# A change to a kernel

A Trainium2 kernel in raw Bass. Each change is traced through the code before it is run; then its result is given, and at the end why.

## The inputs

From the reference program:

~~~python
D_MODEL = 1024
BATCH = 1
SEQ = 512
DEPTH = 1
MEM_LEN = 256
RMS_EPS = 1e-6
RW_HEADS = 8
RW_HEAD_DIM = 64
RW_WIDTH = RW_HEADS * RW_HEAD_DIM
DECAY_LORA = 64
AAA_LORA = 64
LNX_EPS = 64e-5
L2_EPS = 1e-12
SW_HEADS = 8
SW_KV_HEADS = 2
SW_GROUP = SW_HEADS // SW_KV_HEADS
SW_HEAD_DIM = 64
SW_WIDTH = SW_HEADS * SW_HEAD_DIM
SW_KV_WIDTH = SW_KV_HEADS * SW_HEAD_DIM
WINDOW = 128
BLOCK = 128
ROPE_THETA = 10000.0
NEG_INF = -1e30
X_HEADS = 4
X_HEAD_DIM = 128
X_WIDTH = X_HEADS * X_HEAD_DIM
N_BRANCHES = 3
IN_SPLITS = (RW_WIDTH, RW_WIDTH, RW_WIDTH, DECAY_LORA, AAA_LORA, RW_WIDTH,
             SW_WIDTH, SW_KV_WIDTH, SW_KV_WIDTH, SW_WIDTH,
             X_WIDTH, X_WIDTH,
             N_BRANCHES * D_MODEL)
IN_WIDTH = sum(IN_SPLITS)
N_MEM = 256
A_HEADS = 8
HEAD_DIM = 64
A_WIDTH = A_HEADS * HEAD_DIM
IDX_HEADS = 4
IDX_DIM = 64
TOPK_MAX = 256
Q_BLOCK = 128
B_GROUPS = 8
B_WIDTH = D_MODEL - A_WIDTH
CONV_B_WIDTH = 31
MIX_WIDTH = A_WIDTH + B_WIDTH
D_FF = 2816
def setup_inputs(seed=0):
    out = dict(first_inputs(seed))
    for name, value in second_inputs(seed + 1).items():
        if name != "x":
            out[name + "_2"] = value
    return out
def setup_inputs(seed=0):
    import zlib
    import numpy as np
    out = dict(_drawn_inputs(seed))
    spreads = {}
    factors = {'mem_norm_g': 8.0,
     'w2': 3.443,
     'a0': 2.819,
     'k_k': 3.345,
     'lnx_g': 2.698,
     'lnx_b': 8.0,
     'q_norm_g': 8.0,
     'k_norm_g': 8.0,
     'sinks': 8.0,
     'xq_norm_g': 8.0,
     'xk_norm_g': 8.0,
     'norm_mix_g_2': 3.431,
     'conv_b_b_2': 3.574,
     'ln_b_g_2': 5.698,
     'ln_b_b_2': 7.142,
     'norm_cross_g_2': 8.0,
     'norm_mem_g_2': 8.0,
     'norm_ffn_g_2': 3.988,
     'ffn_conv_b_2': 6.032,
     'norm_final_g_2': 2.952}
    for name, (base, spread) in spreads.items():
        noise = np.random.default_rng([zlib.crc32(name.encode()), seed]).standard_normal(out[name].shape)
        drawn = base * np.exp(spread * noise) if base else spread * noise
        out[name] = __import__('jax').numpy.asarray(drawn.astype(out[name].dtype))
    for name, factor in factors.items():
        out[name] = (out[name] * factor).astype(out[name].dtype)
    return out
~~~

## The kernel

This version passes the check below. Parts that the changes do not touch are left out, as marked.

~~~python
import math
from contextlib import ExitStack
import numpy as np
import concourse.bass as bass
from concourse import mybir
P = 128
T = 512
NT = T // P
D = 1024
KD = D // P
M = 256
HD = 64
# ... lines 13 to 19 left out
PB = 8
MASKED = -1e30
# ... lines 22 to 26 left out
COLS = {}
# ... lines 28 to 34 left out
    COLS[_name] = (sum(n for _, n in COLS.values()), _n)
NCOLS = sum(n for _, n in COLS.values())
# ... lines 37 to 43 left out
def constants():
# ... lines 45 to 49 left out
    row, col = i[:, None], i[None, :]
# ... lines 51 to 85 left out
    after = np.where(col > row, MASKED, 0.0)
# ... lines 87 to 90 left out
class Signal:
    def __init__(self, sem):
        self.sem, self.n = sem, 0
    def inc(self, ins):
        ins.then_inc(self.sem, 1)
        self.n += 1
def build(nc, xt, memt, mem2t, weights, cols_d, cst_d, wa2_d, pos_d, pos2_d, out_d):
# ... lines 98 to 103 left out
    with ExitStack() as ctx:
# ... lines 105 to 112 left out
        cols = sb("cols", [P, NCOLS])
# ... lines 114 to 131 left out
        ya, yb, yc = take(4, T), take(4, T), take(4, T)
# ... lines 133 to 138 left out
        memq = mem.rearrange("p a b -> p (a b)").rearrange("p (a b) -> p a b", a=4)
# ... lines 140 to 142 left out
        skd, sv = take(2, T), take(NT, P)
        SP, PT = take(4, T), take(2, T)
# ... lines 145 to 173 left out
        mix = take(8, T)
        q2, qi, kd, kid = take(4, T), take(2, T), take(T), take(T)
        vwi = take(NT, 68)
# ... lines 177 to 211 left out
        def col(name, i=0, n=1, of=cols):
            o, m = COLS[name]
            assert i + n <= m
            return of[:, o + i:o + i + n]
        def con(name, i=0, n=P):
            o, m = CST[name]
            return cst[:, o + i * n:o + (i + 1) * n]
        def tok(t, n=P):
            return slice(t * n, (t + 1) * n)
# ... lines 221 to 226 left out
        v_done, v_read = signal("vbank_done"), signal("vbank_read")
        a_done, a_read = signal("abank_done"), signal("abank_read")
        o_done, o_read = signal("obank_done"), signal("obank_read")
# ... lines 230 to 238 left out
        bias_ready, exp_done, p_ready, pt_ready = (signal(n) for n in ("bias_ready", "exp_done", "p_ready", "pt_ready"))
# ... lines 240 to 253 left out
        operand_ready, sum_done, sum_read, qc_ready = (signal(n) for n in (
# ... lines 255 to 296 left out
        CROSSKV = [(who, n or KD) for who, n in stage_groups("cross kv", "conv norm")]
# ... lines 298 to 308 left out
        for first in (FRONT + 5 * KD, FRONT + 6 * KD, FRONT + 4 * KD, FRONT + 7 * KD, *range(GLU, GLU + 4 * KD, KD),
                      *range(FRONT, FRONT + 4 * KD, KD), *range(GLU + 4 * KD, GLU + 8 * KD, KD)):
# ... lines 311 to 321 left out
        CHUNKS = []
# ... lines 323 to 329 left out
        for first in (GLU - 64, OUT2 + 32, OUT2 + 32 + 64):
# ... lines 331 to 335 left out
        for p in range(NPANEL):
            ids = source[p * PB:(p + 1) * PB]
            parts = [0] + [b for b in range(1, PB) if ids[b] != ids[b - 1] + 1 or ids[b] % PB == 0] + [PB]
# ... lines 339 to 342 left out
        for g, (_, n) in enumerate(groups):
# ... lines 344 to 351 left out
        for m, (_, a, b, at) in enumerate(CHUNKS):
            if (at + 4 * (b - a)) % PB == 0:
                last_user[at // PB] = chunk_end(m)
        def group_panel(g):
            return sum(n for _, n in groups[:g]) // PB
# ... lines 357 to 364 left out
            return bank[4:8] if n % 2 == 0 else bank[0:4]
        def halves_of(a):
            return a[:, 0:HT], a[:, HT:T]
# ... lines 368 to 385 stand in the diff
            for hd in range(4):
                for j in range(2):
                    score = [[(xq[:, hd, tok(2 * j + u_)], km[:, hd, :])] for u_ in range(2)]
                    pv = [(lambda o: o[:, 0:2 * P],
                           [(vm[:, s, tok(hd)], lambda pt, s=s: pt[:, 2 * s * P:2 * (s + 1) * P]) for s in range(2)])]
                    dst = yc[:, hd, tok(j, 2 * P)]
                    jobs.append((M, P ** -0.5, score, None, None, pv, lambda o: o[:, 0:2 * P], dst, dst))
            return jobs
        def sparse_jobs():
            jobs = []
# ... lines 396 to 411 stand in the diff
            for hd in range(4):
                for j in range(2):
                    score = [[(qc[:, 2 * hd + c, tok(2 * j + u_)], k2[:, 2 * hd + c, :]) for c in range(2)] for u_ in range(2)]
                    pv = [(lambda o, c=c: o[:, 2 * c * P:2 * (c + 1) * P],
                           [(v2[:, s, tok(2 * hd + c)], lambda pt, s=s: pt[:, 2 * s * P:2 * (s + 1) * P]) for s in range(2)])
                          for c in range(2)]
                    jobs.append((M, (2 * P) ** -0.5, score, None, None, pv,
# ... lines 419 to 427 stand in the diff
        SPLIT = 14
        POOL_TAPS = TAPS - 1 + SPLIT - 1
        def even_fills(i):
            return 1, 1, 1
        def sparse_fills(i):
            return (1, 1, 1) if i % 2 == 0 else (1, 0, 1)
        def issued(fills, i):
            return sum(sum(fills(k)) for k in range(i + 1))
        block = ctx.enter_context(nc.Block())
        @block.tensor
        def _(pe):
            mm = nc.tensor.matmul
            bufs = {"att": (SP, PT), "sq": kk, "lo": sq}
            def slot(i):
                return bufs["lo"][:, i, :] if i < 4 else bufs["sq"][:, i - 4, :]
# ... lines 443 to 552 left out
            def other_rows(last):
                pe_rows.inc(last)
                pe.wait_ge(pe_rows.sem, pe_rows.n)
            rings = {"v": (2, v_done, v_read), "a": (4, a_done, a_read), "o": (6, o_done, o_read)}
            def take_bank(kind):
                b0, done, read = rings[kind]
                n = state[kind]
                state[kind] += 1
                if n >= 2:
                    pe.wait_ge(read.sem, n - 1)
                return bank[b0 + n % 2]
            def take_pair(kind):
                _, _, read = rings[kind]
# ... lines 566 to 570 left out
            def norm_sums(ones, norms, tiles, n=T, first=0):
                for i in range(norms):
                    o = take_bank("a")
                    for c in range(tiles):
                        state["sq"] += 1
                        pe.wait_ge(sq_ready.sem, state["sq"])
                        s = slot(first + i * tiles + c)
                        last = mm(o[:, 0:n], ones, s[:, 0:n], start=c == 0, stop=c == tiles - 1)
                    a_done.inc(last)
            def norm_total():
                state["total"] += 1
                pe.wait_ge(total_ready.sem, state["total"])
                single("a", con("ones"), slot(0))
            def single(kind, lhsT, rhs, n=T):
# ... lines 585 to 606 stand in the diff
                        att["p"] += 1
                        pe.wait_ge(p_ready.sem, att["p"])
                        o = take_bank("a")
                        pbuf = bufs["att"][0][:, (att["p"] - 1) % 4]
                        for s in range(nk // P):
                            for u_ in range(U):
                                last = nc.tensor.transpose(o[:, (U * s + u_) * P:(U * s + u_ + 1) * P],
# ... lines 614 to 632 stand in the diff
                for n in range(2):
                    for c in range(KD):
                        if g == 0 and n == 0:
                            next_h()
                        last = mm(o[:, n * M:(n + 1) * M], weight(), memg[:, c, :], start=c == 0, stop=c == KD - 1)
                        if g == 1 and n == 1 and c < KD - 1:
                            h_used.inc(last)
# ... lines 640 to 644 left out
            single("a", con("ones"), mem_squares[:, 0, :], M)
            memory_keys(1)
            for n in range(4):
                for _ in dense_tokens_pairs(memg, 2, normed=n == 0):
# ... lines 649 to 652 left out
            work = stream([hs] * 12)
# ... lines 654 to 656 left out
            norm_sums(con("ones"), 2, 1)
            fill(work, 2 + 4)
            norm_sums(con("ones"), 2, 1, first=2)
            fill(work, 3 * 4)
            fill(work, 2 * 4 + 3)
            pe.wait_ge(cst_in.sem, 16)
            norm_sums(con("head_ones"), 2, 1)
            fill(work, 1 + 4 + 3)
            norm_sums(con("head_ones"), 2, 1, first=2)
            finish(work)
            work = dense_tokens_pairs(h, NT)
            fill(work, 4)
            norm_sums(con("head_ones"), 1, 1, first=4)
            finish(work)
            dense(h)
            work = stream([hs] * 20)
            pe.wait_ge(norm_applied.sem, 2 + 4 + 4)
            def decay_sums(i):
                pe.wait_ge(lora_ready.sem, 1)
                single("a", wa2[0:64, tok(i)], lwa[0:64, :])
                single("a", wa2[64:128, tok(i)], lwa[64:128, :])
# ... lines 678 to 697 stand in the diff
            gates_from = state["o"]
            n_ml = n_xx = 0
            pe.wait_ge(head_done.sem, 4)
            for t in range(NT):
                for hb in range(2):
                    it = 2 * t + hb
                    heads = [(4 * hb + j, (4 * hb + j) // 2, 64 * (j % 2)) for j in range(4)]
                    def gram(o, slot_, lhs, rhs):
                        done = []
                        for j, (hd, i, p0) in enumerate(heads):
                            at = (2 * slot_ + j // 2) * P
                            done.append(mm(o[:, j % 2, at:at + P], lhs[p0:p0 + 64, i, tok(t)], rhs[p0:p0 + 64, i, tok(t)],
                                           start=True, stop=True))
                        return done[2:]
                    def chunk_gram(o, slot_, lhs, rhs):
                        done = []
                        for j, (hd, i, p0) in enumerate(heads):
                            at = (2 * slot_ + j // 2) * C
                            for c in range(2):
                                cols_ = tok(2 * t + c, C)
                                last = mm(o[64 * c:64 * c + 64, j % 2, at:at + C], lhs[p0:p0 + 64, i, cols_], rhs[p0:p0 + 64, i, cols_],
# ... lines 719 to 721 left out
                    def chunk_products(o, lhs, rhs, n=C):
                        for j in range(4):
                            for c in range(2):
                                rows = slice(64 * c, 64 * c + 64)
# ... lines 726 to 807 left out
                for c in range(2):
# ... lines 809 to 814 left out
                    for hd in range(8):
                        i, p0 = hd // 2, 64 * (hd % 2)
# ... lines 817 to 819 left out
                    if cc < 7:
                        o = take_bank("v")
                        for hd in range(8):
                            i, p0 = hd // 2, 64 * (hd % 2)
# ... lines 824 to 830 left out
            work = stream([hs] * 8)
# ... lines 832 to 847 left out
            pe.wait_ge(v_read.sem, state["v"])
# ... lines 849 to 853 left out
            work = stream([hs] * 12)
# ... lines 855 to 862 left out
            for t in range(SEL):
                nk = (2 + t) * P
                for hd in range(4):
                    p0 = 64 * (hd % 2)
# ... lines 867 to 870 left out
            for i in range(4):
                single("v", con("rot2"), q2[:, i, :])
                fill(work)
            finish(work)
            pe.wait_ge(rope_done.sem, 6 + 8)
            pe.wait_ge(norm_applied.sem, NA + 1)
            def conv_mean():
# ... lines 878 to 880 left out
                for i in range(4):
                    last = mm(o[:, :], con("ones"), mix[:, 4 + i, :], start=i == 0, stop=i == 3)
                end_group(last)
            def conv_variance():
                o = dense_bank()
                for i in range(4):
                    pe.wait_ge(squares_ready.sem, i + 1)
                    last = mm(o[:, :], con("ones"), slot(i), start=i == 0, stop=i == 3)
                end_group(last)
            def cross_kv():
                for n in range(8):
                    yield from dense_pairs([mem2[:, c, :] for c in range(KD)], M)
# ... lines 893 to 899 stand in the diff
            for j in range(6):
                for c in range(4):
                    last = mm(bank[2 + j][:, :], weight(), mix[:, c, :], start=c == 0, stop=False)
# ... lines 903 to 906 left out
            for j in range(6):
                for c in range(4):
                    last = mm(bank[2 + j][:, :], weight(), mix[:, 4 + c, :], start=False, stop=c == 3)
                end_group(last)
            for j in range(2):
                o = dense_bank()
                for c in range(KD):
                    last = mm(o[:, :], weight(), mix[:, c, :], start=c == 0, stop=c == KD - 1)
# ... lines 915 to 918 left out
            def square_sum():
                state["total"] += 1
                pe.wait_ge(total_ready.sem, state["total"])
                sum_done.inc(mm(bank[7][:, :], con("ones"), slot(0), start=True, stop=True))
# ... lines 923 to 929 stand in the diff
            def set_begin():
                g = state["group"]
                pe.wait_ge(dense_dve.sem, reads("dve", g - 2))
                if g == start["ffn pairs"] + 1:
                    pe.wait_ge(dense_act.sem, reads("act", g))
                a, b, c, d = set_banks(g - start["ffn pairs"])
                return (a[:, 0:HT], a[:, HT:T], d[:, 0:HT], d[:, HT:T], c[:, 0:HT], b[:, 0:HT], c[:, HT:T])
            pe.wait_ge(a_read.sem, state["a"])
            for n in range(2 * (HF - 1)):
                p1, p2, p3, p4, p5, p6, p7 = set_begin()
                w = [weight() for _ in range(2 * KD)]
                sums = wsum[:, n % 2]
                def product(o, lhs, rhs):
                    for c in range(4):
                        last = mm(o, lhs(c), rhs(c), start=c == 0, stop=c == 3)
                    return last
                def summed(i):
                    pe.wait_ge(wsum_ready.sem, 4 * (SETS + n) + i + 1)
                    return lambda c: sums[:, i, tok(c)]
                product(p1, lambda c: w[c], lambda c: h[:, c, 0:HT])
                part_done.inc(product(p2, lambda c: w[4 + c], lambda c: h[:, 4 + c, 0:HT]))
# ... lines 951 to 1001 left out
        def _(act):
            fn = nc.scalar.activation
            bufs = {"att": (SP, PT), "sq": kk, "lo": sq}
# ... lines 1005 to 1022 left out
            def norm_squares(srcs, n=T, scales=None, after=None, first=0, applied=None):
                act.wait_ge(norm_applied.sem, st["norm"] if applied is None else applied)
                for i, s in enumerate(srcs, first):
                    if after is not None:
                        act.wait_ge(dense_dve.sem, after + i + 1)
# ... lines 1028 to 1046 left out
            def silu_in(dst):
                o = dense_in()
                n = st["th"]
                if n >= 2:
                    act.wait_ge(silu_done.sem, n - 1)
                do(fn(dst, o[:, :], ACT.Copy, scale=0.5))
                do(fn(thz[:, n % 2], o[:, :], ACT.Tanh, scale=0.5), th_ready)
                dense_act_inc()
                st["th"] += 1
# ... lines 1056 to 1058 left out
            def copy_dense(dst, src, **kw):
                do(fn(dst, src, ACT.Copy, **kw), dense_act)
# ... lines 1061 to 1066 left out
            def gate():
                o = dense_in()
                n = st["gate"]
                st["gate"] += 1
                if n >= 2:
                    act.wait_ge(gate_used.sem, n - 1)
                do(fn(gt[n % 2], o[:, :], ACT.Tanh, scale=0.5), dense_act)
            def read_through(reading, stage_, pairs):
                while reading["done"] < through(stage_, pairs):
# ... lines 1076 to 1082 stand in the diff
                for i in range(n + 2):
                    read_through(reading, stage_, issued(fills, i - 2))
                    if i in before:
                        before[i]()
                    if i < n:
                        nk, scale, score, mask, sinks, *_ = jobs[i]
                        st["p"] += 1
                        act.wait_ge(bias_ready.sem, st["p"])
                        s = (st["p"] - 1) % 4
                        sbuf = bufs["att"][0][:, s]
                        raw_scores = sbuf
                        if mask is None:
                            act.wait_ge(v_done.sem, v_of[i] + 1)
                            raw_scores = bank[2 + v_of[i] % 2]
                        for u_ in range(len(score)):
                            if sinks is not None:
                                do(fn(small[:, s, 6 + u_:7 + u_], sinks[:, u_:u_ + 1], ACT.Exp, bias=small[:, s, 2 + u_:3 + u_], scale=1.0))
                            do(fn(sbuf[:, u_ * nk:(u_ + 1) * nk], raw_scores[:, u_ * nk:(u_ + 1) * nk], ACT.Exp,
                                  bias=small[:, s, 2 + u_:3 + u_], scale=scale, accum_out=small[:, s, 4 + u_:5 + u_]),
                               exp_done if u_ == len(score) - 1 else act_chain)
                    if i >= 2:
                        nk, _, score, *_ = jobs[i - 2]
# ... lines 1105 to 1111 stand in the diff
                        read_through(reading, stage_, issued(fills, i - 1) + fills(i)[0])
                read_through(reading, stage_, 4 * len(stage_))
            def a_read_inc():
                act.sem_inc(a_read.sem, 1)
                a_read.n += 1
            act.dma_start(cols[:, :], cols_d).then_inc(cols_in.sem, 16)
# ... lines 1118 to 1196 left out
            before = {KK_AT: kk_squares}
            for i in range(4):
                before[DECAY_AT[i] + 1] = lambda i=i: decay_tanh(i)
# ... lines 1200 to 1206 stand in the diff
            act.wait_ge(o_read.sem, 24)
            for t in range(NT):
                for hb in range(2):
                    it = 2 * t + hb
                    read_through(reading, GATED, GATE_PAIRS * it)
                    if hb == 0:
                        if t:
                            act.wait_ge(mn_ready.sem, 2 * t)
                        for dst in (bT, aT[:, :, 0:HD], kT, vT):
                            o = a_in()
                            src = o[:, :] if len(dst.shape) == 2 else o[:, :].rearrange("p (h d) -> p h d", h=8)
                            do(fn(dst, src, ACT.Copy), tm_ready)
# ... lines 1219 to 1245 left out
            def added_squares(first):
                act.wait_ge(norm_applied.sem, st["norm"])
                for i, tile in enumerate(PAIRED):
                    act.wait_ge(x_added.sem, first + i + 1)
# ... lines 1250 to 1302 left out
            for i in range(4):
                copy_dense(q2[:, i], dense_in()[:, :])
# ... lines 1305 to 1310 left out
            def conv_squares():
                for i in range(4):
                    act.wait_ge(conv_ready.sem, 3 + i + 1)
                    do(fn(slot(i), mix[:, 4 + i, :], ACT.Square), squares_ready)
# ... lines 1315 to 1318 left out
            def conv_tanh():
                for i in range(4):
                    act.wait_ge(conv_ready.sem, 3 + 4 + i + 1)
                    do(fn(tmp[:, i], mix[:, 4 + i, :], ACT.Tanh, bias=col("ln_b_b", i, of=half), scale=col("ln_b_g", i, of=half)), conv_th)
# ... lines 1323 to 1329 stand in the diff
            act.wait_ge(norm_applied.sem, st["norm"])
            nc.scalar.preload_act_table_set("natural_log_exp_and_others")
            norm_squares([x[:, i, :] for i in range(KD)], after=reads("dve", start["w_out_2"] - 1))
# ... lines 1333 to 1336 left out
            attention(cross_jobs())
# ... lines 1338 to 1344 left out
            def copy_p1(n):
                g = start["ffn pairs"] + n
# ... lines 1347 to 1370 left out
        def _(dve):
            V = nc.vector
            bufs = {"att": (SP, PT), "sq": kk, "lo": sq}
            def slot(i):
                return bufs["lo"][:, i, :] if i < 4 else bufs["sq"][:, i - 4, :]
            def mean_square(i):
                return bb[:, i, :] if i < 4 else kk[:, 1, :]
            st = {"dense": 0, "v": 0, "gate": 0, "o": 0, "rinv": 0, "square": 0, "used": 0, "tap": 0, "att": 0, "exp": 0}
            mine = [g for g, (w, _) in enumerate(groups) if w == "dve"]
            def do(ins, sig=dve_chain):
                sig.inc(ins)
                dve.wait_ge(sig.sem, sig.n)
            def signal_now(sig):
                dve.sem_inc(sig.sem, 1)
                sig.n += 1
# ... lines 1386 to 1389 left out
            def ts1(out, a, s1, o0, sig=dve_chain):
                do(V.tensor_scalar(out, a, s1, None, o0), sig)
            def stt(out, a, s, b, o0, o1, sig=dve_chain):
# ... lines 1393 to 1401 stand in the diff
                dve.wait_ge(dense_done.sem, g + 1)
                st["dense"] += 1
                return bank[g % 2]
            def gated(j, more):
                g = mine[st["dense"]]
                n = st["gate"]
                st["gate"] += 1
# ... lines 1409 to 1411 left out
                signal_now(gate_used)
                if more:
                    tt(partial[j], partial[j], tmp[:, 2], ADD)
            def read_through(reading, stage_, pairs):
                while reading["done"] < through(stage_, pairs):
                    f = reading["todo"].pop(0)
                    if f is not None:
# ... lines 1419 to 1422 left out
            def add_square(i, last=KD - 1, of=None):
                st["square"] += 1
                dve.wait_ge(square_ready.sem, st["square"])
                if i:
                    to, part = (slot(0), slot(i)) if of is None else (of[:, 0, :], of[:, i, :])
# ... lines 1428 to 1478 left out
            def rope_query(i):
                q = memq[:, i, :]
                for u_ in range(2):
                    rotated_sine(tmp[:, 1], q, HD * u_, HD * u_)
                tt(tmp[:, 0], q, trig[:, 1], MUL)
                tt(q, tmp[:, 0], tmp[:, 1], ADD, rope_done)
            def rope_key(s):
                own = slice(HD * s, HD * s + HD)
                for u_ in range(2):
                    rotated_sine(tmp[:, 1], skn, HD * u_, HD * s)
                    tt(tmp[HD * u_:HD * u_ + HD, 0], skn[own, :], trig[own, 1], MUL)
                tt(skd[:, s, :], tmp[:, 0], tmp[:, 1], ADD, rope_done)
            def rope(dst, src):
                tt(tmp[:, 0], src, trig[:, 1], MUL)
                o = v_in()
                tt(tmp[:, 1], o[:, :], trig[:, 0], MUL, v_read)
                tt(dst, tmp[:, 0], tmp[:, 1], ADD, rope_done)
            def rope_keys():
                tt(tmp[:, 0], kraw, trig[:, 1], MUL)
                o = v_in()
                tt(tmp[:, 1], o[:, :], trig[:, 0], MUL, v_read)
# ... lines 1500 to 1506 stand in the diff
                    read_through(reading, stage_, issued(fills, i - 2))
                    if i < n:
# ... lines 1509 to 1515 stand in the diff
                        o3 = o[:, 0:w].rearrange("p (u n) -> p u n", u=U)
                        if mask is None:
                            do(V.reduce_max(mx, o3, AX))
                        else:
                            for u_ in range(U):
                                part = slice(u_ * nk, (u_ + 1) * nk)
                                do(V.tensor_tensor_reduce(bufs["att"][0][:, s, part], o[:, part], mask, 1.0, TAKEN, ADD, MAX,
                                                          mx[:, u_:u_ + 1]), v_read if u_ == U - 1 else dve_chain)
                        if sinks is None:
                            ts1(nb_, mx, -scale, MUL, bias_ready)
                        else:
                            stt(mx, mx, scale, sinks, MUL, MAX)
                            ts1(nb_, mx, -1.0, MUL, bias_ready)
                    if 1 <= i <= n:
                        nk, scale, score, mask, sinks, *_ = jobs[i - 1]
                        U = len(score)
                        s = st["exp"] % 4
                        st["exp"] += 1
                        dve.wait_ge(exp_done.sem, st["exp"])
                        if mask is None:
                            signal_now(v_read)
                        den = small[:, s, 4:4 + U]
                        if sinks is not None:
                            tt(den, den, small[:, s, 6:6 + U], ADD)
                        do(V.reciprocal(small[:, s, 8:8 + U], den))
# ... lines 1541 to 1550 stand in the diff
                        else:
                            tt(dst, o, gate, MUL, o_read)
                    if i in after:
                        after[i]()
                read_through(reading, stage_, 4 * len(stage_))
            dve.wait_ge(cols_in.sem, 16)
            ts1(half[:, :], cols[:, :], 0.5, MUL, halves)
# ... lines 1558 to 1591 left out
            for i in range(5):
                ri = rinv_refined(i)
                dst = memq[:, i, :] if i < 4 else skn
# ... lines 1595 to 1597 left out
            def shifted(n):
                dve.wait_ge(raw_ready.sem, n + 1)
                cur, prev = raw[:, n % 2, 1:T + 1], raw[:, n % 2, 0:T]
                dst, m = MIXED[n]
# ... lines 1602 to 1609 left out
            def decay_sums(i):
                assert {4 + i, i} <= set(mixed)
                dve.wait_ge(decay_th.sem, 2 * i + 1)
                half_decay = -0.5 * EXP_HALF
                ts(E[0], E[0], half_decay, half_decay, MUL, ADD)
                dve.wait_ge(cst_in.sem, 16)
                do(V.tensor_tensor_scan(E[1], con("restart", 0, T), E[0], 0.0, MUL, ADD))
                sums = E[1].rearrange("p (c t) -> p c t", t=C)
                tt(gexp[:, i, 0:7], sums[:, 0:7, C - 1], sums[:, 0:7, C // 2 - 1], SUB)
                tt(gexp[:, i, 0:7], gexp[:, i, 0:7], sums[:, 1:8, C // 2 - 1], ADD)
                tt(E[2].rearrange("p (c t) -> p c t", t=C), sums, sums[:, :, C // 2 - 1:C // 2].broadcast_to([P, T // C, C]), SUB)
                dve.wait_ge(decay_th.sem, 2 * i + 2)
                tt(E[3], E[2], E[0], SUB, decay_ready)
                ts(E[5], E[5], 0.5, 0.5, MUL, ADD)
                ts(tmp[:, 0], E[5], -1.0, col("k_a", i), ADD, MUL)
                stt(k[:, i, :], tmp[:, 0], 1.0, k[:, i, :], ADD, MUL)
                stt(E[0], r[:, i, :], col("r_k", i), k[:, i, :], MUL, MUL, rk_ready)
                tt(bb[:, i, :], kk[:, i, :], E[5], MUL)
            def decay_apply(i):
# ... lines 1629 to 1634 left out
                o = v_in()
                tt(bonus[:, i, :], o[:, :], v[:, i, :], MUL, v_read)
                signal_now(head_done)
            def first_decay():
                kk_apply()
                decay_sums(0)
            after = {}
            for i in range(4):
                after[1 + i] = lambda i=i: rope_query(i)
                after[DECAY_AT[i] + 1] = lambda i=i: decay_sums(i)
                after[DECAY_AT[i] + 2] = lambda i=i: decay_apply(i)
            for s in range(2):
                after[5 + s] = lambda s=s: rope_key(s)
            after[KK_AT + 1] = first_decay
            after[10] = lambda: dve.wait_ge(silu_done.sem, 8)
# ... lines 1650 to 1656 stand in the diff
                return a.unsqueeze(1).unsqueeze(1).broadcast_to(b22)
            def f4(a):
                return a.rearrange("p (j b t) -> p b j t", j=2, b=2)
            def product(o, slot_):
                return o[:, :, 2 * slot_ * P:2 * (slot_ + 1) * P].rearrange("p b (j t) -> p b j t", j=2)
            def v_pair():
                st["v"] += 2
                dve.wait_ge(v_done.sem, st["v"])
                return vpair
            def o_pair():
                st["o"] += 2
                dve.wait_ge(o_done.sem, st["o"])
                return opair
            incl = mask4(con("inclT"))
            def chunk4(name, i=0):
                return con(name, i, C).unsqueeze(1).unsqueeze(1).broadcast_to([P, 2, 2, C])
# ... lines 1673 to 1790 left out
            def fast_take(name, n):
# ... lines 1792 to 1794 left out
                def both(o):
# ... lines 1796 to 1899 left out
            def conv_centre():
                o = dense_in()
                for i in range(4):
                    stt(mix[:, 4 + i, :], o[:, :], -1.0 / 512, mix[:, 4 + i, :], MUL, ADD, conv_ready)
                signal_now(dense_dve)
            def conv_scale():
                ri = rinv_in(0)
                for i in range(4):
                    tt(mix[:, 4 + i, :], mix[:, 4 + i, :], ri, MUL, conv_ready)
            def conv_gate():
                for i in range(4):
                    dve.wait_ge(conv_th.sem, i + 1)
                    ts(mix[:, 4 + i, :], mix[:, 4 + i, :], col("ln_b_g", i, of=half), col("ln_b_b", i, of=half), MUL, ADD)
# ... lines 1913 to 1919 stand in the diff
            conv_gate()
            for j in range(KD):
                add_tile(j, 1.0, 6)
# ... lines 1923 to 1931 left out
            for n in range(FAST):
                fast_take("cross q", n)
                for c in range(2):
                    tt(qc[:, n + 4 * c, :], tmp[:, c], ri, MUL, qc_ready)
                if n + 2 < FAST:
                    fast_weights("cross q", n + 2)
            signal_now(norm_applied)
            after = {i: (lambda i=i: fast_weights("cross o", i // 4, [i % 4])) for i in range(8)}
# ... lines 1940 to 1961 left out
            def pair_sums(n):
                if n >= 2:
                    dve.wait_ge(dense_done.sem, start["ffn pairs"] + n - 1)
# ... lines 1965 to 1967 left out
            def chunk_sums(m):
                j, k0, k1, at = CHUNKS[m]
# ... lines 1970 to 1973 left out
                elif m % 2 == 0:
                    dve.wait_ge(dense_done.sem, start["ffn pairs"] + 2 * (HF - 1) - 1 + m // 2)
# ... lines 1976 to 1979 left out
            def take_products(c11, c12_c21, c22):
# ... lines 1981 to 1984 left out
                def both(o):
# ... lines 1986 to 2035 left out
            dve.wait_ge(dense_act.sem, reads("act", start["ffn pairs"] - 1))
# ... lines 2037 to 2074 left out
        def _(pool):
# ... lines 2076 to 2079 left out
            dst = [y[:, n] for y in (yc, yb, ya) for n in range(4)]
# ... lines 2081 to 2114 left out
        def _(sp):
# ... lines 2116 to 2128 left out
def kernel(**inputs):
# ... lines 2130 to 2144 left out
    parts = [blocks(a["w_mem_kv"][0]), w_in[17:23], w_in[27:31], w_in[23:27], w_in[31:35]]
# ... lines 2146 to 2163 left out
    cols = np.zeros((P, NCOLS), np.float32)
# ... lines 2165 to 2204 left out
~~~

## The check

Each version is built for the chip and then run in the instruction-level simulator with its race detector on. The run must end, and the outputs must be finite and agree with the reference within bounds. A version can fail by a data race, a semaphore race, a deadlock, NaN or inf, wrong values, a read of memory that it has not written, or a refusal by the build. The simulator fills memory that was never written with NaN and refuses most reads of bytes that still belong to an earlier tile.

## Change 1, to the kernel above

~~~diff
--- before.py
+++ after.py
@@ -368,18 +368,20 @@
         def window_jobs():
             jobs = []
             for b in range(NT):
-                for pair in range(4):
-                    kv = pair // 2
-                    k0 = max(b - 1, 0) * P
-                    nk = (b + 1) * P - k0
-                    score = [[(memq[64 * u_:64 * u_ + 64, pair, tok(b)], skd[64 * u_:64 * u_ + 64, kv, k0:k0 + nk])]
-                             for u_ in range(2)]
-                    pv = [(lambda o, u_=u_: o[64 * u_:64 * u_ + 64, 0:P],
-                           [(sv[:, k0 // P + s, kv * HD:kv * HD + HD], lambda pt, s=s, u_=u_: pt[:, (2 * s + u_) * P:(2 * s + u_ + 1) * P])
-                            for s in range(nk // P)]) for u_ in range(2)]
-                    mask = con("causal", 1) if b == 0 else con("band", 0, 2 * P)
-                    jobs.append((nk, HD ** -0.5, score, mask, col("sinks", 2 * pair, 2), pv,
-                                 lambda o: o[:, 0:P], yb[:, pair, tok(b)], yb[:, pair, tok(b)]))
+                k0 = max(b - 1, 0) * P
+                nk = (b + 1) * P - k0
+                for kv in range(2):
+                    for u_ in range(2):
+                        rows, pairs = slice(64 * u_, 64 * u_ + 64), slice(2 * kv, 2 * kv + 2)
+                        score = [[(memq[rows, 2 * kv + i, tok(b)], skd[rows, kv, k0:k0 + nk])] for i in range(2)]
+                        pv = [(lambda o, rows=rows: o[rows, 0:2 * P],
+                               [(sv[:, k0 // P + s, kv * HD:kv * HD + HD], lambda pt, s=s: pt[:, 2 * s * P:2 * (s + 1) * P])
+                                for s in range(nk // P)])]
+                        mask = con("causal", 1) if b == 0 else con("band", 0, 2 * P)
+                        head = COLS["sinks"][0] + 4 * kv + u_
+                        jobs.append((nk, HD ** -0.5, score, mask, cols[:, head:head + 3:2], pv,
+                                     lambda o, rows=rows: o[rows, 0:2 * P].rearrange("p (i t) -> p i t", i=2),
+                                     yb[rows, pairs, tok(b)], yb[rows, pairs, tok(b)]))
             return jobs
         def memory_jobs():
             jobs = []
@@ -396,16 +398,16 @@
             for b in range(NT):
                 nk = (b + 1) * P
                 mask = con("causal", 1) if b == 0 else sel[:, b - 1, 0:nk]
-                for pair in range(4):
-                    for us in ([0, 1],) if b < 2 else ([0], [1]):
-                        score = [[(q2[64 * u_:64 * u_ + 64, pair, tok(b)], kd[64 * u_:64 * u_ + 64, 0:nk])] for u_ in us]
-                        n = len(us)
-                        pv = [(lambda o, u_=u_: o[64 * u_:64 * u_ + 64, 0:P],
-                               [(vwi[:, s, 0:HD], lambda pt, s=s, i=i, n=n: pt[:, (n * s + i) * P:(n * s + i + 1) * P])
-                                for s in range(nk // P)]) for i, u_ in enumerate(us)]
-                        lo, hi = 64 * us[0], 64 * us[-1] + 64
-                        jobs.append((nk, HD ** -0.5, score, mask, None, pv, lambda o, lo=lo, hi=hi: o[lo:hi, 0:P],
-                                     mix[lo:hi, pair, tok(b)], None))
+                n = 2 if b < 2 else 1
+                for p0 in range(0, 4, n):
+                    for u_ in range(2):
+                        rows, pairs = slice(64 * u_, 64 * u_ + 64), slice(p0, p0 + n)
+                        score = [[(q2[rows, p0 + i, tok(b)], kd[rows, 0:nk])] for i in range(n)]
+                        pv = [(lambda o, rows=rows, n=n: o[rows, 0:n * P],
+                               [(vwi[:, s, 0:HD], lambda pt, s=s, n=n: pt[:, n * s * P:n * (s + 1) * P]) for s in range(nk // P)])]
+                        jobs.append((nk, HD ** -0.5, score, mask, None, pv,
+                                     lambda o, rows=rows, n=n: o[rows, 0:n * P].rearrange("p (i t) -> p i t", i=n),
+                                     mix[rows, pairs, tok(b)], None))
             return jobs
         def cross_jobs():
             jobs = []
@@ -419,9 +421,19 @@
                                  lambda o: o[:, :].rearrange("p (c t) -> p c t", c=2),
                                  oc[:, 2 * hd:2 * hd + 2, tok(j, 2 * P)], None))
             return jobs
+        def paired_with(j, first):
+            return j >= first and (j - first) % 2 == 0
+        def scored_in(i, n, first):
+            return [j for j in (i,) if j < min(n, first)] + [j for j in (i, i + 1) if paired_with(i, first) and j < n]
+        def weighed_in(i, n, first):
+            return [j for j in (i - 3,) if 0 <= j < first and j < n] + [
+                j for j in (i - 4, i - 3) if paired_with(i - 4, first) and j < n]
+        def taken_in(i, n, first):
+            return [j for j in (i - 4,) if 0 <= j < first and j < n] + [
+                j for j in (i - 5, i - 4) if paired_with(i - 5, first) and j < n]
         v_of_jobs = []
         KK_AT = 13
-        DECAY_AT = (13, 16, 19, 22)
+        DECAY_AT = (13, 17, 19, 22)
         MIXED = [(lwa, 12)] + [(k[:, i, :], 4 + i) for i in range(4)] + [
             (dst[:, i, :], m + i) for i in range(4) for dst, m in ((r, 0), (v, 8))]
         GATE_PAIRS = 12
@@ -585,22 +597,41 @@
                 o = take_bank(kind)
                 rings[kind][1].inc(mm(o[:, 0:n], lhsT, rhs, start=True, stop=True))
             att = {"p": 0, "pt": 0}
-            def attention(jobs, work=iter(()), fills=even_fills, inject={}):
+            def attention(jobs, work=iter(()), fills=even_fills, inject={}, first=99):
                 n = len(jobs)
                 v_of = []
                 v_of_jobs.append(v_of)
-                for i in range(n + 3):
-                    if i < n:
-                        nk, _, score, *_ = jobs[i]
+                def scores(js):
+                    lists, lasts = [], []
+                    for j in js:
+                        nk, _, score, *_ = jobs[j]
                         v_of.append(state["v"])
                         o = take_bank("v")
-                        for u_, parts in enumerate(score):
-                            if u_ and parts[0][0].base_partition() != score[0][0][0].base_partition():
-                                other_rows(last)
-                            for c, (a, b) in enumerate(parts):
-                                last = mm(o[:, u_ * nk:(u_ + 1) * nk], a, b, start=c == 0, stop=c == len(parts) - 1)
+                        lists.append([(o[:, u_ * nk:(u_ + 1) * nk], a, b, c == 0, c == len(parts) - 1)
+                                      for u_, parts in enumerate(score) for c, (a, b) in enumerate(parts)])
+                    for both in zip(*lists):
+                        lasts = [mm(to, a, b, start=s, stop=e) for to, a, b, s, e in both]
+                    for last in lasts:
                         v_done.inc(last)
+                def weighed(js):
+                    lists, lasts = [], []
+                    for j in js:
+                        att["pt"] += 1
+                        pe.wait_ge(pt_ready.sem, att["pt"])
+                        o = take_bank("o")
+                        pt = bufs["att"][1][:, (att["pt"] - 1) % 2]
+                        lists.append([(view(o), vs, ps(pt), s == 0, s == len(parts) - 1)
+                                      for view, parts in jobs[j][5] for s, (vs, ps) in enumerate(parts)])
+                    for both in zip(*lists):
+                        lasts = [mm(to, a, b, start=s, stop=e) for to, a, b, s, e in both]
+                    for last in lasts:
+                        o_done.inc(last)
+                for i in range(n + 3):
+                    ready = weighed_in(i, n, first)
+                    scores(scored_in(i, n, first))
                     fill(work, fills(i)[0])
+                    if len(ready) == 2:
+                        weighed(ready)
                     if 2 <= i <= n + 1:
                         nk, _, score, *_ = jobs[i - 2]
                         U = len(score)
@@ -614,19 +645,11 @@
                                                            pbuf[:, u_ * nk + s * P:u_ * nk + (s + 1) * P], con("ident"))
                         a_done.inc(last)
                     fill(work, fills(i)[1])
-                    if i >= 3:
-                        pv = jobs[i - 3][5]
-                        att["pt"] += 1
-                        pe.wait_ge(pt_ready.sem, att["pt"])
-                        o = take_bank("o")
-                        pt = bufs["att"][1][:, (att["pt"] - 1) % 2]
-                        for view, parts in pv:
-                            for s, (vs, ps) in enumerate(parts):
-                                last = mm(view(o), vs, ps(pt), start=s == 0, stop=s == len(parts) - 1)
-                        o_done.inc(last)
+                    if len(ready) == 1:
+                        weighed(ready)
                     fill(work, fills(i)[2])
-                    if i in inject:
-                        inject[i]()
+                    for f in inject.get(i, ()):
+                        f()
             hs = [h[:, c, :] for c in range(KD)]
             def memory_keys(g):
                 o = dense_bank()
@@ -678,20 +701,21 @@
             def bonus_sum(i):
                 pe.wait_ge(rk_ready.sem, i + 1)
                 single("v", con("head_ones"), E[0])
-            inject = {}
+            inject = {i: [] for i in range(99)}
             for i in range(4):
-                inject[DECAY_AT[i]] = lambda i=i: decay_sums(i)
-                inject[DECAY_AT[i] + 2] = lambda i=i: bonus_sum(i)
+                inject[DECAY_AT[i] + 2].append(lambda i=i: bonus_sum(i))
+                if i:
+                    inject[DECAY_AT[i]].append(lambda i=i: decay_sums(i))
             def rotated():
                 pe.wait_ge(rope_done.sem, 6)
             def first_decay():
                 norm_sums(con("head_ones"), 4, 1)
                 decay_sums(0)
-            inject[7] = rotated
+            inject[7].append(rotated)
             assert KK_AT == DECAY_AT[0]
-            inject[KK_AT] = first_decay
+            inject[KK_AT].append(first_decay)
             pe.wait_ge(wa2_in.sem, 16)
-            attention(memory_jobs() + window_jobs(), work, inject=inject)
+            attention(memory_jobs() + window_jobs(), work, inject=inject, first=8)
             finish(work)
             ybs, ycs = ([y[:, c, :] for c in range(4)] for y in (yb, yc))
             work = stream([hs, ybs, hs, ycs] * len(GATES))
@@ -893,7 +917,7 @@
                 for n in range(8):
                     yield from dense_tokens_pairs(mem2, 2)
             work = cross_kv()
-            attention(sparse_jobs(), work, sparse_fills, {26: conv_mean})
+            attention(sparse_jobs(), work, sparse_fills, {26: [conv_mean]}, first=0)
             pe.wait_ge(o_read.sem, state["o"])
             pe.wait_ge(v_read.sem, state["v"])
             pe.wait_ge(a_read.sem, state["a"])
@@ -923,7 +947,7 @@
             fast_stage("cross q", h, h_tiles, h_tiles, {0: square_sum})
             pe.wait_ge(dense_dve.sem, reads("dve", start["cross o"] - 2))
             pe.wait_ge(qc_ready.sem, 4)
-            attention(cross_jobs(), inject={1: lambda: pe.wait_ge(qc_ready.sem, 8)})
+            attention(cross_jobs(), inject={1: [lambda: pe.wait_ge(qc_ready.sem, 8)]})
             fast_stage("cross o", oc, lambda: pe.wait_ge(o_read.sem, state["o"] - 4), lambda: pe.wait_ge(o_read.sem, state["o"]))
             dense_scaled(PAIRED)
             dense(h)
@@ -1076,7 +1100,7 @@
                     if stage_[reading["done"]][0] == "act":
                         reading["todo"].pop(0)()
                     reading["done"] += 1
-            def attention(jobs, stage_=(), todo=(), fills=even_fills, before={}):
+            def attention(jobs, stage_=(), todo=(), fills=even_fills, before={}, first=99):
                 n = len(jobs)
                 v_of = v_of_jobs.pop(0)
                 reading = {"done": 0, "todo": list(todo)}
@@ -1105,7 +1129,7 @@
                         o = a_in()
                         st["pt"] += 1
                         if st["pt"] > 2:
-                            act.wait_ge(o_done.sem, st["pt"] - 2)
+                            act.wait_ge(o_done.sem, st["pt"] - 2 + (i >= 4 and paired_with(i - 4, first)))
                         w = len(score) * nk
                         do(fn(bufs["att"][1][:, (st["pt"] - 1) % 2, 0:w], o[:, 0:w], ACT.Copy), pt_ready)
                         a_read_inc()
@@ -1200,7 +1224,7 @@
                 before[DECAY_AT[i] + 2] = lambda i=i: decay_exps(i)
             attention(memory_jobs() + window_jobs(), FILL1,
                       [lambda n=n: silu_in(yb[:, n]) for n in range(4)] + [lambda n=n: raw_tile(n) for n in range(1, 13)] +
-                      [lambda n=n: silu_in(ya[:, n]) for n in range(4)], before=before)
+                      [lambda n=n: silu_in(ya[:, n]) for n in range(4)], before=before, first=8)
             act.wait_ge(head_done.sem, 4)
             act.wait_ge(silu_done.sem, 12)
             reading = {"done": 0, "todo": [gate] * (2 * len(GATES))}
@@ -1323,7 +1347,7 @@
             attention(sparse_jobs(), CROSSKV,
                       [lambda n=n: copy_dense(k2[:, n, :], dense_in()[:, 0:M]) for n in range(8)] +
                       [lambda n=n: copy_dense(v2[:, :, tok(n)], dense_in()[:, 0:M].rearrange("p (s d) -> p s d", s=2)) for n in range(8)],
-                      sparse_fills)
+                      sparse_fills, first=0)
             conv_squares()
             conv_rinv()
             conv_tanh()
@@ -1393,9 +1417,9 @@
                 do(V.scalar_tensor_tensor(out=out, in0=a, scalar=s, in1=b, op0=o0, op1=o1), sig)
             def copy(out, a, sig=dve_chain):
                 do(V.tensor_copy(out, a), sig)
-            def v_in():
+            def v_in(later=0):
                 st["v"] += 1
-                dve.wait_ge(v_done.sem, st["v"])
+                dve.wait_ge(v_done.sem, st["v"] + later)
                 return bank[2 + (st["v"] - 1) % 2]
             def dense_in():
                 g = mine[st["dense"]]
@@ -1500,7 +1524,7 @@
                 for dst, rows in ((kid, slice(64, 128)), (kd, slice(0, 64))):
                     for u_ in range(2):
                         tt(dst[64 * u_:64 * u_ + 64, :], tmp[rows, 0], tmp[rows, 1], ADD, rope_done if u_ else dve_chain)
-            def attention(jobs, stage_=(), todo=(), fills=even_fills, after={}):
+            def attention(jobs, stage_=(), todo=(), fills=even_fills, after={}, first=99):
                 n = len(jobs)
                 reading = {"done": 0, "todo": list(todo)}
                 for i in range(n + 4):
@@ -1509,7 +1533,7 @@
                         nk, scale, score, mask, sinks, *_ = jobs[i]
                         U = len(score)
                         w = U * nk
-                        o = v_in()
+                        o = v_in(paired_with(i, first))
                         s = st["att"] % 4
                         st["att"] += 1
                         mx, nb_ = small[:, s, 0:U], small[:, s, 2:2 + U]
@@ -1541,10 +1565,10 @@
                         for u_ in range(U):
                             pb = bufs["att"][0][:, s, u_ * nk:(u_ + 1) * nk]
                             ts1(pb, pb, small[:, s, 8 + u_:9 + u_], MUL, p_ready if u_ == U - 1 else dve_chain)
-                    if i >= 4:
-                        _, _, _, _, _, _, view, dst, gate = jobs[i - 4]
+                    for j in taken_in(i, n, first):
+                        _, _, _, _, _, _, view, dst, gate = jobs[j]
                         st["o"] += 1
-                        dve.wait_ge(o_done.sem, st["o"])
+                        dve.wait_ge(o_done.sem, st["o"] + paired_with(j, first))
                         o = view(bank[6 + (st["o"] - 1) % 2])
                         if gate is None:
                             copy(dst, o, o_read)
@@ -1650,7 +1674,7 @@
             shifted(0)
             dve.wait_ge(silu_done.sem, 4)
             attention(memory_jobs() + window_jobs(), FILL1, [None] * 4 + [lambda n=n: shifted(n) for n in range(1, 13)] + [None] * 4,
-                      after=after)
+                      after=after, first=8)
             reading = {"done": 0, "todo": gated_todo(GATES)}
             b22 = [P, 2, 2, P]
             def mask4(a):
@@ -1913,7 +1937,7 @@
                     stt(mix[:, 4 + i, :], tmp[:, i], 1.0, mix[:, 4 + i, :], ADD, MUL, mix_ready)
             after = {t: (lambda t=t: selected(t)) for t in range(SEL)}
             after.update({i: (lambda i=i: conv_taps(4 if i < 16 else 3)) for i in range(SEL, 25)})
-            attention(sparse_jobs(), CROSSKV, [None] * 16, sparse_fills, after)
+            attention(sparse_jobs(), CROSSKV, [None] * 16, sparse_fills, after, first=0)
             assert st["tap"] >= len(rest)
             conv_centre()
             conv_scale()
~~~

### Trace

1. Hunks in order.
 - `window_jobs`: a job now holds two heads with the same row half `rows` (pairs 2kv, 2kv+1) in place of both halves of one pair. Sinks become `cols[:, head:head+3:2]`, and PV is one 256-column product.
 - `sparse_jobs`: the same regrouping, with n = 2 for b < 2 and n = 1 after.
 - New `paired_with`, `scored_in`, `weighed_in`, `taken_in`. `DECAY_AT[1]` goes from 16 to 17.
 - PE `attention`: `scores(js)` and `weighed(js)` interleave two jobs into two banks of ring v (2, 3) or o (6, 7). `other_rows` is no longer called here.
 - `inject` becomes lists, and the callers pass `first`=8, 0 or the default 99.
 - ACT: the PT reuse wait on `o_done` gains +1 at some trips.
 - DVE: `v_in(later)`, `taken_in`, and the `o_done` wait gain +1 for the first job of a pair.

2. Job indexing for the window. b, kv, u_ gives 4*2*2 = 16 jobs. `memory_jobs` gives 4*2 = 8. The list is 24 long, memory at 0..7 and window at 8..23, so `first=8` pairs (8,9), (10,11), ..., (22,23). Each pair has u_ = 0 and 1 with equal b and kv, so the lists zipped are of equal length.

3. Sinks. Old: `col("sinks", 2 * pair, 2)`, column 2*pair + u_. New: base + 4kv + u_ and base + 4kv + u_ + 2, which are 2*(2kv)+u_ and 2*(2kv+1)+u_. `head:head+3:2` yields exactly two columns, so `stt(mx, mx, scale, sinks, ...)` sees [P,2] against [P,2]. The values agree with the old ones.

4. PV columns. P is stored per u as `u_*nk`, and the transposes write at (U*s+u_)*P. With U = 2, `pt[:, 2*s*P:2*(s+1)*P]` is chunk s for both heads. The destination `yb[rows, pairs, tok(b)]` is 64 x 2 x 128, matching the view `(i t)`. For n = 1 the sparse view is 64 x 1 x 128, and this also matches.

5. Do two row tiles write one PSUM bank together? The Trainium skill's PSUM page says different row tiles may not access one bank at once. In `scores` each job takes its own bank (`take_bank("v")` alternates 2 and 3), and both products inside a job sit on the same 64 rows. The interleaved halves therefore go to different banks, which closes this suspicion and accounts for the unused `other_rows`.

6. The v ring at the first trips. `take_bank` reads `if n >= 2: pe.wait_ge(read.sem, n - 1)`, so use n waits until uses 0..n-2 are read. Let V0 be the uses before this attention. Job j < 8 is use V0+j and needs jobs up to j-2 read. `scored_in(j,24,8)` returns [j] for j < 8, as before.

7. Who signals `v_read` for a memory job? Its mask is None. DVE trip i runs `do(V.reduce_max(mx, o3, AX))`, which increments only `dve_chain`. The read is signalled in the next trip, inside `if 1 <= i <= n:`, by `dve.wait_ge(exp_done.sem, st["exp"])` and then `if mask is None: signal_now(v_read)`. So job j's `v_read` comes from DVE trip j+1, after the `if i < n:` part of that trip. For masked jobs the last `tensor_tensor_reduce` increments `v_read` in trip j itself.

8. The memory jobs by hand. PE trip 7 scores job 7 and needs job 5's read, from DVE trip 6. DVE trip 7 takes job 7's max, then signals job 6's read. `v_read` then stands at V0+7. Nothing else uses ring v up to here: the `bonus_sum` calls start at DECAY_AT[0]+2 = 15, `rotated` only waits on `rope_done`, and `rope_query` and `rope_key` print no `v_in`.

9. PE trip 8. `scored_in(8, 24, 8)`: the first list is empty since 8 < min(24, 8) is false, and the second gives [8, 9]. `scores` takes both banks before any product, because the loop `for j in js` holds `o = take_bank("v")` and the `mm` calls stand in the later `for both in zip(*lists)`. Job 8 is use V0+8 and waits for `v_read` >= V0+7, which is met. Job 9 is use V0+9 and waits for `v_read` >= V0+8, which is the read of job 7.

10. DVE trip 8. The first part is job 8: `o = v_in(paired_with(8, 8))` gives `later` = 1. `st["v"]` becomes V0+9, and `dve.wait_ge(v_done.sem, st["v"] + later)` waits for V0+10, the scores of jobs 8 and 9. The signal for job 7 is further down the same trip, under `if 1 <= i <= n`.

11. Can another engine free it? ACT trip 7 can do job 7's exponentials: `bias_ready` came from DVE trip 7, so `exp_done` rises. ACT reads bank 2 or 3 for mask None, but no `v_read` increment shows in its printed attention; the only release is DVE's `signal_now(v_read)`. DVE is one in-order stream and stands before that line. The `after` entries for trip 7 ran earlier and print no `signal_now(v_read)`. The `read_through` call at the head of trip 8 runs `shifted(1)`, which reads a `raw` tile behind `raw_ready`.

12. Could `later` alone be to blame? Even with a wait of only V0+9, job 8's product is not issued until job 9's `take_bank` returns. PE waits for DVE and DVE for PE. Under the old code trip 8 needed only job 6's read, already given in DVE trip 7.

13. The later pairs, briefly. Jobs 10, 11 need job 9's read, which the masked reduce gives in DVE trip 9, so a pair after a masked pair is fine. Sparse starts at `first=0` with masked jobs only, preceded by read `rope` uses. The cycle therefore arises only where a pair follows an unmasked job. The cross attention has `first=99`, so no pairs.

14. The o side. `weighed_in(12,24,8)` gives [8, 9] and `weighed_in(11,24,8)` gives nothing, since 11-4 = 7 is not paired and 8 is not below `first`. At trip 12 both PT slots are needed: job 9's transposes are issued in PE trip 11, so its `pt_ready` can come first. `taken_in` gives jobs 8 and 9 in DVE trip 13. The ACT +1 applies at trips 12, 14 and so on, where job 10 overwrites job 8's slot after both products end. No second fault shows here.

15. Weighing. The regrouping, sinks, bank separation and PT reuse hold on the printed lines. The transition from memory job 7 to the pair (8, 9) is a closed cycle: PE needs job 7's `v_read`, which DVE issues only after a wait on the scores that PE is holding back. It depends on no schedule and is met before any output of the window branch. The forecast is a deadlock.

Verdict before the run: it deadlocks (chance of passing: 3 in 100).

### Result

The version deadlocked.

~~~text
DeadlockException: Deadlock detected!
simulate(): machine quiescent with 35 timeline(s) still parked — deadlock:
  core 0 I-13257: parked on SemWait { wait: SyncWait { sync_type: semaphore, id: 142, ant_name: Some("th_ready"), wait_mode: sem_ge_imm, wait_value: Some(9), wait_reg: None }, receive_overhead_ns: 35 }
  core 0 I-13622: parked on SemWait { wait: SyncWait { sync_type: semaphore, id: 116, ant_name: Some("dense_done"), wait_mode: sem_ge_imm, wait_value: Some(28), wait_reg: None }, receive_overhead_ns: 0 }
  core 0 I-544: parked on SemWait { wait: SyncWait { sync_type: semaphore, id: 120, ant_name: Some("vbank_read"), wait_mode: sem_ge_imm, wait_value: Some(8), wait_reg: None }, receive_overhead_ns: 29 }
[cut]
~~~

## Trying a fix

Steps 7 to 11 found this fault. The third line, I-544 parked on `vbank_read` for 8, is PE's `take_bank("v")` for job 9 (`n - 1` with `n` = 9, so V0 is 0). The `th_ready` 9 and `dense_done` 28 waits are likely downstream; the message is cut. DVE must release job 7 before `v_in`.

~~~diff
--- before.py
+++ after.py
@@ -1534,4 +1534,7 @@
                         U = len(score)
                         w = U * nk
+                        if i and paired_with(i, first) and jobs[i - 1][3] is None:
+                            dve.wait_ge(exp_done.sem, st["exp"] + 1)
+                            signal_now(v_read)
                         o = v_in(paired_with(i, first))
                         s = st["att"] % 4
@@ -1557,5 +1560,5 @@
                         st["exp"] += 1
                         dve.wait_ge(exp_done.sem, st["exp"])
-                        if mask is None:
+                        if mask is None and not paired_with(i, first):
                             signal_now(v_read)
                         den = small[:, s, 4:4 + U]
~~~

At trip 8 `st["exp"]` counts jobs 0 to 6, so the new wait asks for job 7's exponential, which ACT reaches in its trip 7 without the paired scores. The release then lets PE take job 9's bank, and the second edit keeps one `v_read` per job. Later pairs follow masked jobs. The bonus sums fall after odd trips or trip 24, so their order holds. The risk is a second fault in left-out decay, selection or dense code. Chance of passing: 82 in 100.

The patched version passed the check.

The run confirms that the early release breaks the cycle at the first pair; the patched version was not run on a chip. It cures the fault and keeps all the pairing. It gives up one overlap: DVE no longer takes job 8's maximum while ACT may still be at job 7's exponentials. The cause gives V0 as 0 and the park as PE's. The first is inferred from the 8, since earlier ring uses are left out; the second is read from the semaphore and step 10, since DVE, whose `do` also waits on `v_read`, is held before that in trip 8, at its `v_done` wait. No other printed place needs mending.

## Why change 1 failed

The rule that decides the case is in the code: a wait must not stand, in an in-order stream, before the increment that it depends on through another engine. `scores` makes a pair's first product depend on both banks. Before the change one job was scored per trip, so the late release of an unmasked job was needed only a trip later. A chip run (not run) would hang too, as the Trainium skill's debugging-hangs page lists unsatisfiable semaphore waits as a cause.

The trace in hindsight. The forecast was right, by the real cause. Steps 9 and 10 decided it, after step 7 found how late an unmasked job's read is signalled.

Step 11 has a false detail: "The `after` entries for trip 7 ran earlier". The keys of `after` are 1 to 6, 10, 14, 15, 18, 19, 20, 21, 23 and 24, so trip 7 has none; the conclusion is unaffected. The same step took `read_through` to be harmless although part of its body is left out, and the results agree.

The trace named no second fault, and the pass of the patched version supports its closings on sinks, PV columns and the o ring.

To carry over. When a change makes a producer take two ring slots before issuing either product, check at each such pair whether every release that it needs can be signalled without first passing the consumer's wait on that pair, particularly where the preceding jobs release late.
